# A change to a kernel

A Trainium2 kernel in Tile. Each change is traced through the code before it is run; then its result is given, and at the end why.

## The inputs

From the reference program:

~~~python
D_MODEL = 1024
BATCH = 1
SEQ = 1024
DEPTH = 2
GRID_W = 64
CTX_LEN = 256
D_MIX = D_MODEL
N_GROUPS = 4
GROUP_W = D_MIX // N_GROUPS
NA_HEADS = 4
NA_HEAD_DIM = GROUP_W // NA_HEADS
NA_WIN_R_MAX = 8
NA_WIN_C = 16
POOL_WINDOWS = (2, 4, 8, 16)
POOL_CH = GROUP_W // len(POOL_WINDOWS)
FNO_GROUPS = 4
FNO_CH = GROUP_W // FNO_GROUPS
MLA_HEADS = 4
MLA_NOPE = 64
MLA_ROPE = 32
MLA_V = GROUP_W // MLA_HEADS
MLA_Q_RANK = 256
MLA_KV_RANK = 128
ROPE_BASE = 10000.0
Q_BLOCK = 128
PROJ_SIZES = (GROUP_W, GROUP_W, GROUP_W, GROUP_W, GROUP_W, MLA_Q_RANK, MLA_KV_RANK, MLA_ROPE)
D_IN = 5 * GROUP_W + MLA_Q_RANK + MLA_KV_RANK + MLA_ROPE
N_EXPERTS = 16
EC_CAPACITY_FACTOR = 2
D_EXPERT = 1024
EPS = 1e-6
kernel_name = 'hybrid_diffusion_parallel_head_groups'
~~~

The reference program's inputs, by name, type and shape:

~~~text
x: float32 [1, 1024, 1024]
c: float32 [1, 1024]
ctx: float32 [1, 256, 1024]
c_ctx: float32 [1024]
ada_w: float32 [2, 1024, 6144]
ada_b: float32 [2, 6144]
norm1_g: float32 [2, 1024]
norm2_g: float32 [2, 1024]
w_in: float32 [2, 1024, 1696]
na_bias: float32 [2, 4, 15, 31]
pool_w: float32 [2, 4, 64, 64]
pool_scale: float32 [2, 256]
fno_w: float32 [2, 256, 256]
mla_q_norm: float32 [2, 256]
mla_w_uq: float32 [2, 256, 384]
mla_kv_norm: float32 [2, 128]
mla_w_uk: float32 [2, 128, 256]
mla_w_uv: float32 [2, 128, 256]
grp_norm: float32 [2, 4, 256]
w_out: float32 [2, 1024, 1024]
router_w: float32 [2, 1024, 16]
exp_w_gate: float32 [2, 16, 1024, 1024]
exp_w_up: float32 [2, 16, 1024, 1024]
exp_w_down: float32 [2, 16, 1024, 1024]
final_norm: float32 [1024]
~~~

## The kernel

This version passes the check below. Parts that the changes do not touch are left out, as marked.

~~~python
import itertools
import numpy as np
import concourse.bass as bass
import concourse.tile as tile
from concourse import mybir
from concourse.masks import make_identity
F32 = mybir.dt.float32
F32R = mybir.dt.float32r
I32 = mybir.dt.int32
U32 = mybir.dt.uint32
AF = mybir.ActivationFunctionType
ALU = mybir.AluOpType
AX = mybir.AxisListType
L = 1024
LC = 256
D = 1024
DEPTH = 2
NT = 8
NTC = 2
KT = 8
H = 4
NE = 16
CAP = 128
CAPC = 32
EPS = 1e-6
WIN_C = 16
NEG = -1e30
NWP = 6
NM = 4
# ... lines 30 to 35 stand in the diff
SMALL = ((16, 28), (64, 6), (256, 8), (512, 7))
MLA_SCALE = 96 ** -0.5
C_QA, C_KA, C_VA, C_PL, C_FL, C_QC = 0, 256, 512, 768, 1024, 1280
V_N1, V_N2, V_QN, V_KN, V_GN = 0, 8, 16, 18, 19
V_ROWS = 27
def f32(ap):
    return ap.bitcast(F32)
class Kernel:
    def __init__(self, nc, tc, a, dbg=None):
        self.nc, self.tc, self.a, self.dbg = nc, tc, a, dbg or {}
    def wpage(self, shape, dt=F32, name="wp"):
        return self.sb.tile(shape, dt, name=name, tag="wp", bufs=NWP)
    def half(self, shape, dt=F32, name="hp"):
        return self.sb.tile(shape, dt, name=name, tag="hp", bufs=NHP)
    def small(self, shape, dt=F32, name="sm"):
        n = int(np.prod(shape[1:]))
        size, bufs = next((z, b) for z, b in SMALL if n <= z)
        return self.sb.tile(shape, dt, name=name, tag=f"s{size}", bufs=bufs)
    def b1(self, shape, name="b1"):
        return self.ps.tile(shape, F32, name=name, tag="b1", bufs=8 - NM)
    def m1(self, shape, name="m1"):
        return self.ps.tile(shape, F32, name=name, tag="m1", bufs=NM)
    def split(self, hi, lo, src, scale=None, lo_on=None):
        if scale is None:
            self.nc.scalar.activation(hi, src, AF.Copy)
            (lo_on or self.nc.vector).tensor_tensor(lo, src, f32(hi), ALU.subtract)
        else:
            self.nc.scalar.activation(hi, src, AF.Copy, scale=scale)
            self.nc.vector.scalar_tensor_tensor(lo, src, scale, f32(hi), op0=ALU.mult, op1=ALU.subtract)
    def mm(self, out, l, r, start, stop):
        self.nc.tensor.matmul(out, l, r, start=start, stop=stop)
    def mm3(self, out, lh, ll, rh, rl, start, stop):
        self.mm(out, lh, rh, start, False)
        self.mm(out, lh, rl, False, False)
        self.mm(out, ll, rh, False, stop)
# ... lines 71 to 82 stand in the diff
        nc.vector.tensor_scalar(t, t, -0.5, 1.5, op0=ALU.mult, op1=ALU.add)
        nc.vector.tensor_tensor(out, r, t, ALU.mult)
    def sumsq(self, out, src, width):
        scr = self.scr
        self.nc.scalar.activation(scr[:, :width], src, AF.Square, accum_out=out)
    def brow(self, out, row, width):
        self.nc.sync.dma_start(out, bass.AP(tensor=row.tensor, offset=row.offset, ap=[[0, 128], [1, width]]))
    def setup(self):
        nc, a, cs = self.nc, self.a, self.cst
        self.scr = cs.tile([128, 1024], mybir.dt.bfloat16, name="scr")
        self.mhalf = cs.tile([128, 16], F32, name="mhalf")
        nc.gpsimd.memset(self.mhalf, -0.5)
        self.ident = cs.tile([128, 128], F32, name="ident")
        make_identity(nc, self.ident)
        self.ident2 = cs.tile([128, 64], F32, name="ident2")
        nc.vector.tensor_tensor(self.ident2, self.ident[:, :64], self.ident[:, 64:], ALU.add)
        rows = self.half([128, 128], name="vrows")
        nc.scalar.dma_start(rows, a["vrows"])
        p = self.b1([128, 128])
        self.tr(p, rows)
        self.vec = cs.tile([128, 128], F32, name="vec")
        nc.vector.tensor_copy(self.vec, p)
        self.cc = cs.tile([128, KT, 32], F32, name="cc")
        nc.vector.memset(self.cc, 0.0)
        o = DEPTH * V_ROWS
        for r in range(2):
# ... lines 109 to 116 left out
    def ada(self, i, r, ahead=0):
        nc, a = self.nc, self.a
        p, w = None, {}
        for s in range(KT + ahead):
            if s < KT:
                w[s] = [self.half([128, 1024], name="ada_w") for _ in range(2)]
# ... lines 123 to 138 left out
        nc.vector.tensor_tensor(m, p, b, ALU.add)
# ... lines 140 to 145 left out
    def mod_feature(self, i, m):
# ... lines 147 to 154 left out
        for c in range(2):
            nc.vector.tensor_scalar(f[:, c, 1], f[:, c, 1], 1.0, None, op0=ALU.add)
            nc.vector.tensor_tensor(f[:, c, 1], f[:, c, 1], g, ALU.mult)
# ... lines 158 to 160 left out
    def load_x(self, t):
        x = self.half([128, 1024], name="x")
        self.nc.sync.dma_start(x, self.xin[t * 128:(t + 1) * 128, :])
        return x
    def take_x(self, t):
        if t in self.early:
            return self.early.pop(t)
        if t not in self.xs:
            return self.load_x(t)
        nc, x = self.nc, self.xs.pop(t)
        place, yh, yl = self.extra
        for n in range(2):
# ... lines 173 to 176 left out
            nc.vector.tensor_tensor(x[:, s], p, x[:, s], ALU.add)
        return x
    def normed(self, t0, n):
        xn = []
        ss = self.small([128, 4], name="ss1")
        for t in range(n):
            x = self.take_x(t0 + t)
            self.sumsq(ss[:, t:t + 1], x, 1024)
            xn.append(x)
        r = self.small([128, 4], name="rs1")
        self.rstd(r[:, :n], ss[:, :n], n, 1024)
        for t in range(n):
            self.nc.vector.tensor_scalar(xn[t], xn[t], r[:, t:t + 1], None, op0=ALU.mult)
# ... lines 190 to 195 left out
    def norm1_start(self):
        xn = self.normed(0, 4)
        o = [self.half([128, 2, 512], name="xnT") for _ in range(4)]
        for k in range(KT):
# ... lines 200 to 202 left out
            else:
                self.nc.scalar.activation(dst, p, AF.Copy)
        return o
    def norm1(self, i, side, start, then):
        nc = self.nc
        f = self.modf[i]
        self.hT = [[self.half([128, 1024], F32R, name=f"hT{k}") for k in range(KT)],
                   [self.wpage([128, 2, 1024], F32R, name=f"hTl{k}") for k in range(4)]]
        self.hTc = [self.wpage([128, 8, 256], F32R, name=f"hTc{j}") for j in range(2)]
        for t0, n in GROUPS[i]:
            c = int(t0 >= NT)
            if t0 == 0 and start:
                src = lambda k: start[k // 2][:, k % 2]
            else:
                src = lambda k, xn=self.normed(t0, n): self.normed_T(xn, k)
            for k in range(KT):
                p = src(k)
                y = self.small([128, 512], name="yn")[:, :n * 128]
                nc.scalar.activation(y, p, AF.Identity, bias=f[:, c, 0, k:k + 1], scale=f[:, c, 1, k:k + 1])
# ... lines 222 to 226 left out
            else:
                next(side, None)
# ... lines 229 to 234 left out
    def proj_latent(self, i):
# ... lines 236 to 247 left out
        def tile(t):
# ... lines 249 to 256 left out
            nc.scalar.activation(q[:, t % 2], p[:, :384], AF.Copy)
            nc.vector.tensor_copy(kr[:, t % 2], p[:, 384:])
        return [(load if t == 0 else None, lambda t=t: tile(t)) for t in range(NT + NTC)]
    def proj_va(self, i):
# ... lines 261 to 282 left out
        return [(load if t == 0 else None, lambda t=t: pair(t)) for t in range(0, NT + NTC, 2)]
    def proj_feat(self, i, c0, put, putc):
# ... lines 285 to 294 left out
        def compute(m):
            hi, lo = w[m]
            p = [self.m1([128, 512], name="pF") for _ in range(2)]
# ... lines 298 to 301 left out
            for n in range(2):
                put(m, n * 512, p[n])
            if putc is not None:
# ... lines 305 to 309 left out
    def put_q(self, tiles, alloc):
        def put(m, t0, p):
            for h in (2 * m, 2 * m + 1):
                r, o = (slice(0, 64), slice(64, 128))[::1 - 2 * (h % 2)]
                if t0 == 0:
                    tiles[h] = alloc(h)
                q = tiles[h][:, t0:t0 + p.shape[1]]
                self.nc.scalar.activation(q[r], p[r], AF.Copy, scale=0.125)
                self.nc.vector.scalar_tensor_tensor(q[o], p[r], 0.125, f32(q[r]), op0=ALU.mult, op1=ALU.subtract)
        return put
    def put_k(self, tiles, alloc):
        nc = self.nc
        def put(m, t0, p):
            for h in (2 * m, 2 * m + 1):
                r, o = (slice(0, 64), slice(64, 128))[::1 - 2 * (h % 2)]
                if t0 == 0:
                    tiles[h] = alloc(h)
                hi, lo = [x[:, t0:t0 + p.shape[1]] for x in tiles[h]]
                nc.scalar.activation(hi[r], p[r], AF.Copy)
                nc.vector.tensor_tensor(lo[r], p[r], f32(hi[r]), ALU.subtract)
                nc.scalar.activation(hi[o], p[r], AF.Copy)
                nc.vector.tensor_copy(lo[o], lo[r])
        return put
# ... lines 333 to 338 left out
    def pool_weights(self, i):
# ... lines 340 to 347 left out
        nc.gpsimd.tensor_tensor(w, w, sc.rearrange("p (m f) -> p m f", m=2), ALU.mult)
        return w
    def pool_mix(self, w, us, n, out):
# ... lines 351 to 354 left out
        T = lambda o, x, y: nc.vector.tensor_tensor(o, x, y, ALU.add)
        for m, u in enumerate(us):
# ... lines 357 to 367 left out
            for s, r in ((b1, slice(0, 64)), (b2, hi)):
                nc.vector.scalar_tensor_tensor(o[r], s[r, 8:8 + n], self.pw[r, m, 0:1], u[r, 8:8 + n], op0=ALU.mult,
                                               op1=ALU.subtract)
                for e, lo in ((0, 0), (8, n - 8)):
                    t = self.small([128, 8], name="pled")
                    nc.vector.tensor_tensor(t[r], s[r, 8 + lo:16 + lo], self.pedge[r, m, e:e + 8], ALU.mult)
# ... lines 374 to 382 left out
    def fno_weights(self, i):
# ... lines 384 to 389 left out
        for k in range(2):
# ... lines 391 to 393 left out
            nc.scalar.activation(raw[:, k], p, AF.Copy)
# ... lines 395 to 398 left out
    def fourier(self, i, fl, out):
# ... lines 400 to 402 left out
        for m in range(2):
            nc.vector.tensor_reduce(xa[:, m], fl[m].rearrange("p (t s) -> p s t", s=2), axis=AX.X, op=ALU.add)
# ... lines 405 to 416 left out
        nc.vector.tensor_scalar(nyq, pn, 1.0 / 256, None, op0=ALU.mult)
        U = []
        for s, op in ((0, ALU.add), (1, ALU.subtract)):
# ... lines 420 to 442 left out
        cT = [self.half([128, 1024], name="cT") for _ in range(2)]
        for n in range(2):
# ... lines 445 to 461 left out
            nc.scalar.activation(fs, F[1], AF.Copy)
            j = int(n == 0)
            top = 1024 - 256 * n - j
            for f in range(2):
                nc.vector.tensor_tensor(cT[f][:, cols], F[0][:, f], fs[:, f], ALU.subtract)
                nc.vector.tensor_tensor(cT[f][:, top:768 - 256 * n:-1], F[0][:, f, j:], fs[:, f, j:], ALU.add)
            yield
        for f in range(2):
            nc.vector.tensor_copy(cT[f][:, 512:513], nyq[:, f:f + 1])
        self.untranspose(cT, NT, out)
        yield
    def fourier_ctx(self, i, fl, out):
# ... lines 474 to 490 left out
        cT = self.small([128, 2, 256], name="cTc")
        for f in range(2):
# ... lines 493 to 498 left out
            nc.vector.tensor_copy(cT[:, f], p)
        self.untranspose([cT[:, 0], cT[:, 1]], NTC, out)
    def untranspose(self, cT, n, out):
        for t in range(n):
            p = self.b1([128, 256], name="unT")
            for f in range(2):
                self.tr(p[:, f * 128:(f + 1) * 128], cT[f][:, t * 128:(t + 1) * 128])
            out(t, p)
    def pt_split(self, *args):
        for _ in self.pt_steps(*args):
            pass
    def pt_steps(self, hi, lo, P, nchunk):
        for c0 in range(0, nchunk, 4):
            n = min(4, nchunk - c0)
            p = self.b1([128, 4, 128], name="pT")
            for c in range(n):
                self.tr(p[:, c], P[:, (c0 + c) * 128:(c0 + c + 1) * 128])
            self.split(hi[:, c0:c0 + n], lo[:, c0:c0 + n], p[:, :n])
            yield
# ... lines 518 to 523 left out
    def heads_T(self, o2):
        oT = self.small([128, 256], name="oT")
        self.nc.scalar.activation(oT, o2, AF.Copy)
        return oT
    def inv_sums(self, sums):
        rs = self.small([128, 2], name="rr")
        self.nc.vector.tensor_reduce(rs, sums, axis=AX.X, op=ALU.add)
        self.nc.vector.reciprocal(rs, rs)
        return rs
    def put_heads(self, oT, rs, out):
# ... lines 534 to 537 left out
        for q in range(2):
            nc.scalar.activation(out(q), p[:, q], AF.Copy, scale=rs[:, q:q + 1])
    def pipeline(self, units, side=iter(())):
        n = len(units)
        E = mybir.EngineType
        with self.tc.manual_schedule(engines={E.PE, E.DVE, E.Activation}):
            for s in range(-1, n + 5):
# ... lines 545 to 551 left out
                while todo:
                    todo = [g for g in todo if next(g, self) is not self]
                if s >= 3 and s % 2 and s - 3 < n:
                    units[s - 3].values(0)
                if s >= 4 and not s % 2 and s - 4 < n:
                    units[s - 4].values(1)
                if s >= 5 and s % 2 and s - 5 < n:
                    units[s - 5].finish()
                next(side, None)
            for _ in side:
                pass
    def ctx_units(self, q, k, v, scale, out):
        nc, K = self.nc, self
        class Unit:
            def __init__(u, h, j, first):
                u.h, u.j, u.first = h, j, first or u
            def scores(u):
                u.S = K.b1([128, 256], name="Sc")
                qs = slice(u.j * 128, (u.j + 1) * 128)
                ls, rs = q(u.h), k(u.h)
                for n, (l, r) in enumerate(zip(ls, rs)):
# ... lines 573 to 575 left out
                if scale != 1.0:
                    nc.vector.tensor_scalar(u.nm, u.nm, scale, None, op0=ALU.mult)
                yield
            def exps(u):
                if u.j == 0:
                    u.sums = K.small([128, 2, 1], name="smA")
                u.P = K.small([128, 256], name="Pc")
                nc.scalar.activation(u.P, u.S, AF.Exp, bias=u.nm, scale=scale, accum_out=u.first.sums[:, u.j])
                yield
            def turn(u):
# ... lines 586 to 589 left out
                yield from K.pt_steps(u.first.pch[:, :, qq], u.first.pcl[:, :, qq], u.P, 2)
            def values(u, part):
                if part == 0:
                    u.o2 = K.b1([128, 256], name="oA")
                    u.rs = K.inv_sums(u.sums)
                K.pv1(u.o2, v(u.h)[part], u.pch[:, part], u.pcl[:, part], part == 0, part == 1)
                if part:
                    u.oT = K.heads_T(u.o2)
            def finish(u):
                K.put_heads(u.oT, u.rs, lambda j: out(u.h, j))
# ... lines 600 to 605 left out
    def bias_tables(self, i, h):
# ... lines 607 to 610 left out
        src = bass.AP(tensor=pad.tensor, offset=pad.offset + (i * H + h) * 15 * 128, ap=[[1, 64], [128, 15], [1, 64]])
        nc.sync.dma_start(raw[0:64, 0:15], src)
        nc.sync.dma_start(raw[64:128, 1:16], src)
        for _ in range(4):
            yield
        tt = self.wpage([128, 23, 64], name="tt")
        m = self.cmask[:, None, :].to_broadcast([128, 14, 64])
        nc.gpsimd.tensor_tensor(tt[:, 0:14], raw[:, 1:15, ::-1], m, ALU.add)
# ... lines 619 to 623 left out
    def units_a(self, i, out):
        nc, k = self.nc, self
        class Unit:
# ... lines 627 to 636 left out
            def scores(u):
# ... lines 638 to 641 left out
                u.P = k.half([128, 6 * 128 + 256], name="PA")
# ... lines 643 to 645 left out
                def window(j, S, c):
                    nc.vector.tensor_tensor_reduce(out=u.P[:, c], in0=S, in1=bias[:, c], op0=ALU.add, op1=ALU.max,
                                                   scale=1.0, scalar=-3e38, accum_out=mx[:, j:j + 1])
# ... lines 649 to 661 left out
            def exps(u):
                if u.q == 0:
                    u.sums = k.small([128, 2, 2], name="smA")
                w, P, sm = u.w, u.P, u.first.sums[:, u.q]
                if u.inner:
                    nc.gpsimd.memset(P[:, w:w + 64], 0.0)
                nc.scalar.activation(P[:, u.n * 128:u.n * 128 + 256], u.S[1][:, 256:], AF.Exp, bias=u.nm,
                                     accum_out=sm[:, 1:2])
                yield
                nc.scalar.activation(P[:, :w], P[:, :w], AF.Exp, bias=u.nm, accum_out=sm[:, 0:1])
                yield
            def turn(u):
                if u.q == 0:
                    u.pth, u.ptl = k.wpage([128, 8, 256], F32R, name="pth"), k.wpage([128, 8, 256], F32R, name="ptl")
# ... lines 676 to 682 left out
                yield from k.pt_steps(pth[:, 6:8, qq], ptl[:, 6:8, qq], u.P[:, u.n * 128:], 2)
                yield from k.pt_steps(pth[:, c0:c0 + u.n, qq], ptl[:, c0:c0 + u.n, qq], u.P, u.n)
            def values(u, part):
                ch = [(c, k.vA[(u.c_lo + c) // 2][:, (u.c_lo + c) % 2, u.h]) for c in range(6 if u.inner else 4)]
                ch += [(6 + c, k.vA[4][:, c, u.h]) for c in range(2)]
                n = len(ch) // 2
                if part == 0:
                    u.o2 = k.b1([128, 256], name="oA")
                    u.rs = k.inv_sums(u.sums)
                for j in range(part * n, part * n + n):
                    c, v = ch[j]
                    k.pv1(u.o2, v, u.pth[:, c], u.ptl[:, c], j == 0, j == len(ch) - 1)
                if part:
                    u.oT = k.heads_T(u.o2)
            def finish(u):
                k.put_heads(u.oT, u.rs, lambda q: out(u.h, 2 * u.g + q))
# ... lines 699 to 705 left out
    def rope(self, x, heads, t0, n):
        nc = self.nc
        for half in range(2):
# ... lines 709 to 713 left out
            nc.vector.tensor_tensor(t[0], v1, c, ALU.mult)
            nc.vector.tensor_tensor(t[1], v2, s, ALU.mult)
            nc.vector.tensor_tensor(t[2], v1, s, ALU.mult)
            nc.vector.tensor_tensor(t[3], v2, c, ALU.mult)
            nc.vector.tensor_tensor(v1, t[0], t[1], ALU.subtract)
            nc.vector.tensor_tensor(v2, t[2], t[3], ALU.add)
    def mla_prep(self, i, ctx_q):
# ... lines 721 to 735 left out
        for t0 in range(0, NT + NTC, 2):
            c = t0 == NT
            do_q = ctx_q or not c
            src, kr = self.tokD[t0 // 2]
            src = [src[:, t] for t in range(2)]
            if not c:
                self.rope(kr.rearrange("p t (h d) -> p t h d", h=1), 1, t0, 2)
            rows = [self.half([128, 1024], name="qkvr") for _ in range(2)]
            ss = self.small([128, 2, 2], name="ssD")
            for t in range(2):
                if do_q:
                    self.sumsq(ss[:, 0, t:t + 1], src[t][:, :256], 256)
                self.sumsq(ss[:, 1, t:t + 1], src[t][:, 256:], 128)
            rs = self.small([128, 2, 2], name="rsD")
            if do_q:
                self.rstd(rs[:, 0], ss[:, 0], 2, 256)
            self.rstd(rs[:, 1], ss[:, 1], 2, 128)
            for t in range(2):
                if do_q:
                    nc.vector.tensor_scalar(src[t][:, :256], src[t][:, :256], rs[:, 0, t:t + 1], None, op0=ALU.mult)
                nc.vector.tensor_scalar(src[t][:, 256:], src[t][:, 256:], rs[:, 1, t:t + 1], None, op0=ALU.mult)
            lq = self.half([128, 2, 2, 256], F32R, name="lTq") if do_q else None
            lk = self.small([128, 2, 256], F32R, name="lTkv")
            for kk in range(0 if do_q else 2, 3):
                p = self.b1([128, 256], name="lT")
                for t in range(2):
                    self.tr(p[:, t * 128:(t + 1) * 128], src[t][:, kk * 128:(kk + 1) * 128])
# ... lines 763 to 765 left out
            for t in range(2):
                cs = slice(t * 128, (t + 1) * 128)
                row = rows[t]
                if do_q:
# ... lines 770 to 772 left out
                    nc.scalar.activation(row[:, :384], p, AF.Copy)
# ... lines 774 to 778 left out
                nc.scalar.activation(kv[:, :, :64], p[:, :256].rearrange("p (h d) -> p h d", h=H), AF.Copy)
                nc.gpsimd.tensor_copy(kv[:, :, 64:], kr[:, t, None, :].to_broadcast([128, H, 32]))
                nc.scalar.activation(row[:, 768:], p[:, 256:], AF.Copy)
# ... lines 782 to 784 left out
    def head_T(self, hi, lo, src, c0):
        n = src.shape[1]
        p = self.b1([128, 512], name="hT4")
        for t in range(n):
            self.tr(p[:96, t * 128:(t + 1) * 128], src[:, t, c0:c0 + 96])
# ... lines 790 to 800 left out
    def heads(self, h):
        self.qT[h] = [self.half([128, 1024], F32R, name=f"qT{h}") for _ in range(2)]
        self.kT[h] = [self.half([128, 1024], F32R, name=f"kT{h}") for _ in range(2)]
        q, k = self.pair
        for j in range(2):
            cols = slice(512 * j, 512 * j + 512)
            for dst, src in ((self.kT[h], k[j]), (self.qT[h], q[j])):
                self.head_T(dst[0][:, cols], dst[1][:, cols], src, 96 * (h % 2))
                yield
    def prep_d(self, i, ctx_q):
# ... lines 811 to 814 left out
        nc.sync.dma_start(kc, self.rows(NT, 2, 384, 768))
        yield
        qc = None
        if ctx_q:
            qc = self.half([128, 2, 384], name="qc")
            nc.sync.dma_start(qc, self.rows(NT, 2, 0, 384))
# ... lines 821 to 826 left out
        yield from self.heads(0)
# ... lines 828 to 842 left out
    def units_d(self, i, out):
        nc, k, sc = self.nc, self, MLA_SCALE
        class Unit:
# ... lines 846 to 848 left out
            def scores(u):
# ... lines 850 to 864 left out
                nc.vector.tensor_scalar(u.nm, u.nm, sc, None, op0=ALU.mult)
                yield
            def exps(u):
# ... lines 868 to 870 left out
                u.P = k.half([128, 1024], name="PA")
                u.Pc = k.small([128, 256], name="Pc")
                for j, P in enumerate((u.P[:, :512], u.P[:, 512:], u.Pc)):
                    nc.scalar.activation(P, u.S[j], AF.Exp, bias=u.nm, scale=sc, accum_out=sm[:, j:j + 1])
                    yield
            def turn(u):
                if u.q == 0:
                    u.pth, u.ptl = k.wpage([128, 8, 256], F32R, name="pth"), k.wpage([128, 8, 256], F32R, name="ptl")
# ... lines 879 to 882 left out
                yield from k.pt_steps(f.pth[:, :, qq], f.ptl[:, :, qq], u.P, 8)
                yield from k.pt_steps(f.pch[:, :, qq], f.pcl[:, :, qq], u.Pc, 2)
            def values(u, part):
                if part == 0:
                    u.o2 = k.b1([128, 256], name="oA")
                    u.rs = k.inv_sums(u.sums)
                for c in range(5 * part, 5 * part + 5):
                    ph, pl = (u.pth[:, c], u.ptl[:, c]) if c < 8 else (u.pch[:, c - 8], u.pcl[:, c - 8])
                    k.pv1(u.o2, k.vD[c // 2][:, c % 2, u.h], ph, pl, c == 0, c == 9)
                if part:
                    u.oT = k.heads_T(u.o2)
            def finish(u):
                k.put_heads(u.oT, u.rs, lambda q: out(u.h, 2 * u.g + q))
                u.done(u.h, 2 * u.g + 1)
        units = []
        for h in range(H):
            for g in range(4):
                for q in range(2):
                    units.append(Unit(h, g, q, units[-1] if q else None))
        return units
    def load_wout(self, i, ahead=2):
        self.wo = []
        raw = {}
        for s in range(KT + ahead):
            if s < KT:
                raw[s] = self.half([128, 1024], name="wor")
                self.nc.sync.dma_start(raw[s], self.a["w_out"][i, s * 128:(s + 1) * 128, :])
            k = s - ahead
            if k >= 0:
                hi = self.half([128, 1024], F32R, name="woh")
                lo = self.half([128, 1024], F32R, name="wol")
                o = i * V_ROWS + V_GN + k
                r = raw.pop(k)
                self.nc.gpsimd.tensor_scalar(r, r, self.vec[:, o:o + 1], None, op0=ALU.mult)
# ... lines 917 to 922 stand in the diff
        nc.gpsimd.memset(rw, 0.0)
        nc.sync.dma_start(rw[:, :, :16], a["router_w"][i].rearrange("(k p) e -> p k e", p=128))
# ... lines 925 to 931 stand in the diff
            self.mod_row(b2, i, 3, c)
            self.mod_row(a2, i, 4, c)
            g2 = self.half([128, 1024], name="g2")
# ... lines 935 to 969 stand in the diff
            late = t >= n * 2 - 2
            (nc.vector if late else nc.gpsimd).tensor_tensor(x, x, mg, ALU.add)
            nc.sync.dma_start(self.xacc[row, :], x)
# ... lines 973 to 979 stand in the diff
            for k4 in range(2):
                tp = self.b1([128, 4, 128], name="h2p")
                for k in range(4):
                    self.tr(tp[:, k], mg[:, (4 * k4 + k) * 128:(4 * k4 + k + 1) * 128])
# ... lines 984 to 997 stand in the diff
                for _ in range(ROUNDS):
                    next(side, None)
            self.router(rw, h2T, self.affTc if P == 4 else affT[:, P // 2, (P % 2) * 256:(P % 2) * 256 + 256])
            if P in (1, 3):
                for _ in side:
                    pass
                side = self.topk(affT[:, P // 2], CAP, P // 2)
        if i + 1 < DEPTH:
            for _ in self.ada(i + 1, 0, ahead=2):
                next(side, None)
        for _ in side:
            pass
    def router(self, rw, h2T, dst):
        nc = self.nc
        p = self.b1([128, 256], name="lg")
        for k in range(KT):
            s = 32 * (k % 4)
            nc.tensor.matmul(p[s:s + 32], rw[:, k], h2T[:, k], start=(k < 4), stop=(k >= 4), tile_position=(0, s))
        part = self.small([128, 256], name="lpart")
        nc.scalar.activation(part, p, AF.Copy)
        lg = self.b1([128, 2, 16], name="lgs")
        for j in range(2):
            self.mm(lg[:, j], part[:, j * 128:(j + 1) * 128], self.rsel, True, True)
        mx = self.small([128, 2], name="lmx")
        nc.vector.tensor_reduce(mx, lg, axis=AX.X, op=ALU.max)
        e = self.small([128, 2, 16], name="lex")
        nc.vector.tensor_tensor(e, lg, mx[:, :, None].to_broadcast([128, 2, 16]), ALU.subtract)
        nc.scalar.activation(e, e, AF.Exp)
        nc.vector.tensor_reduce(mx, e, axis=AX.X, op=ALU.add)
        nc.vector.reciprocal(mx, mx)
        nc.vector.tensor_tensor(e, e, mx[:, :, None].to_broadcast([128, 2, 16]), ALU.mult)
# ... lines 1029 to 1031 left out
        nc.scalar.activation(dst, p[:16], AF.Copy)
# ... lines 1033 to 1061 left out
    def choose(self):
# ... lines 1063 to 1067 left out
        nc.vector.tensor_scalar(i1, i1, float(L // 2), None, op0=ALU.add)
        d = self.small([16, CAP], name="chd")
        nc.vector.tensor_tensor(d, i0, ri, ALU.subtract)
        nc.vector.tensor_tensor(d, d, m, ALU.mult)
        nc.vector.tensor_tensor(d, d, ri, ALU.add)
        nc.vector.tensor_tensor(m, v0, r1, ALU.max)
        return self.columns(m, d)
    def choose_ctx(self):
        nc = self.nc
        for _ in self.topk(self.affTc, CAPC, 2):
            pass
# ... lines 1079 to 1081 left out
        for j in range(4):
            s = slice(32 * j, 32 * j + 32)
            nc.vector.tensor_scalar(fi[:, s], f0, 4.0, float(4 * L + j), op0=ALU.mult, op1=ALU.add)
            nc.vector.tensor_copy(vals[:, s], v)
        return self.columns(vals, fi)
    def moe(self, i, with_ctx):
        nc, a = self.nc, self.a
        last = i == DEPTH - 1
        def weights():
# ... lines 1091 to 1096 left out
            for n, w in enumerate(order):
                for k2 in range(4):
                    raw = self.wpage([128, 2, 1024], name="ewr")
# ... lines 1100 to 1106 left out
        ready = [next(stream) for _ in range(AHEAD[i])]
# ... lines 1108 to 1132 left out
        def prep_x(st):
            sh, sl = [self.half([128, 8, 128], F32R, name="xs") for _ in range(2)]
            self.pt_split(sh, sl, st["xg"], 8)
# ... lines 1136 to 1138 left out
        def gemm(xT, xc, pc):
            p = [self.m1([128, 512], name="moeP") for _ in range(2)]
            sh, sl = xT
            late = []
            for k in range(KT):
                hi, lo, raw = ready.pop(0)
                late.append((k, raw))
# ... lines 1146 to 1148 left out
                if xc is not None and len(late) == CXB:
                    for kk, r in late:
# ... lines 1151 to 1154 left out
                    late = []
                ready.extend(itertools.islice(stream, 1))
            return p
        def gate_up(e, st, nxt):
# ... lines 1159 to 1164 left out
            if nxt is not None:
                prep_x(nxt)
            pu = gemm(st["x"], xc, cx[:, 1] if with_ctx else None)
            for n in range(2):
                s = slice(n * 512, (n + 1) * 512)
                nc.vector.tensor_tensor(g[:, s], pu[n], g[:, s], ALU.mult)
            st["g"] = g
            if with_ctx:
                gc = self.small([128, 256], name="egc")
                nc.scalar.activation(gc, cx[:, 0], AF.Silu)
                nc.vector.tensor_tensor(gc, cx[:, 1], gc, ALU.mult)
                st["gc"] = gc
        def prep_h(st):
            hh, hl = [self.half([128, 8, 128], F32R, name="ehs") for _ in range(2)]
            self.pt_split(hh, hl, st["g"], 8)
# ... lines 1180 to 1182 left out
        def down(e, st):
# ... lines 1184 to 1186 left out
            for n in range(2):
                s = slice(n * 512, (n + 1) * 512)
                nc.vector.scalar_tensor_tensor(y[:, s], p[n], gal[:, e:e + 1], gt2[:, s], op0=ALU.mult, op1=ALU.mult)
            if e == NE - 1:
                yh, yl = [self.half([128, 1024], F32R, name="eyp") for _ in range(2)]
# ... lines 1192 to 1195 left out
            if e < NE - 1 or not last:
                nc.gpsimd.indirect_dma_start(out=self.xacc, in_=y, in_offset=None, compute_op=ALU.add,
                                             out_offset=bass.IndirectOffsetOnAxis(ap=idl[:, e:e + 1], axis=0))
            if with_ctx:
                yc = self.small([128, 256], name="eyc")
                nc.vector.scalar_tensor_tensor(yc, cx, gac[:, e:e + 1], gt2q, op0=ALU.mult, op1=ALU.mult)
                nc.gpsimd.indirect_dma_start(out=xq, out_offset=bass.IndirectOffsetOnAxis(ap=idc[:, e:e + 1], axis=0),
                                             in_=yc, in_offset=None, compute_op=ALU.add)
        cur, prev = gather(0), None
        prep_x(cur)
        for e in range(NE):
# ... lines 1207 to 1213 left out
            if prev is not None:
# ... lines 1215 to 1217 left out
        self.xin = self.xacc
        self.xs = {t: self.load_x(t) for t in range(NT)}
# ... lines 1220 to 1227 left out
    def final(self):
# ... lines 1229 to 1231 left out
        tiles = {}
        for t0 in range(0, NT + 2, 2):
            if t0 < NT:
                ss = self.small([128, 2], name="ss1")
                tiles[t0] = ss, [self.take_x(t0 + t) for t in range(2)]
                for t in range(2):
                    self.sumsq(ss[:, t:t + 1], tiles[t0][1][t], 1024)
            if t0:
                ss, xs = tiles.pop(t0 - 2)
                r = self.small([128, 2], name="rs1")
                self.rstd(r, ss, 2, 1024)
                for t, x in enumerate(xs):
                    if t == 0:
                        nc.vector.scalar_tensor_tensor(x, x, r[:, :1], fn, op0=ALU.mult, op1=ALU.mult)
                    else:
                        nc.scalar.activation(x, x, AF.Copy, scale=r[:, 1:])
                        nc.gpsimd.tensor_tensor(x, x, fn, ALU.mult)
                    nc.sync.dma_start(a["out"][(t0 - 2 + t) * 128:(t0 - 1 + t) * 128, :], x)
    def tap(self, name, fn):
        if name in self.dbg:
            fn(self.dbg[name])
    def layer(self, i, stop=None):
        nc, a = self.nc, self.a
        last = i == DEPTH - 1
        rows = L if last else L + LC
        self.xacc = self.dr.tile([rows, D], F32, name=f"xacc{i}")
        self.hrow = self.dr.tile([rows, D], F32, name=f"hrow{i}")
        self.cat = self.dr.tile([rows, D], F32, name=f"cat{i}")
        def keep(g, t0):
            def put(t, p):
                o = self.small([128, 256], name="og")
                nc.scalar.activation(o, p, AF.Copy)
                r0 = (t0 + t) * 128
                nc.sync.dma_start(self.cat[r0:r0 + 128, g * 256:(g + 1) * 256], o)
            return put
        def keep_heads(g, t0, n, one=False):
            o = {}
            per = 8 if one else min(n, 4)
            def put(h, t):
                j = t // per
                if j not in o:
                    o[j] = (self.wpage if one else self.half if n > 2 else self.small)([128, per, 256], name="oh")
                return o[j][:, t % per, h * 64:(h + 1) * 64]
            def done(h, t):
                if h == H - 1 and t % 2:
# ... lines 1277 to 1282 stand in the diff
        if i == 0:
            start = self.norm1_start()
            chunks[0][0]()
            for _ in self.ada(0, 0):
                pass
            self.tables()
        ada = (x for r in (1, 2) for x in self.ada(i, r, ahead=2))
        self.norm1(i, ada, start, chunks[0][0] if i else lambda: None)
        cp = nc.scalar.activation
        fl, pu, puc = {}, {}, {}
        flc = None if last else self.small([128, 2, 256], name="flc")
        def put_fl(m, t0, p):
            if t0 == 0:
                fl[m] = self.half([128, 1024], name="fl")
            cp(fl[m][:, t0:t0 + 512], p, AF.Copy)
        def put_pl(m, t0, p):
            if t0 == 0:
                pu[m] = self.pool_buf(L)
            cp(pu[m][:, 8 + t0:8 + t0 + 512], p, AF.Copy)
        def put_plc(m, t0, p):
            puc[m] = self.pool_buf(LC)
            cp(puc[m][:, 8:8 + LC], p, AF.Copy)
        qa, ka, qac, kac = {}, {}, {}, {}
        kept = {}
        def kc_alloc(h):
            if h % 2 == 0:
                kept["k"] = self.half([128, 2, 2, 256], F32R, name="kAc")
# ... lines 1310 to 1317 left out
        chunks += self.proj_feat(i, C_FL, put_fl, ctx(lambda m, t0, p: cp(flc[:, m], p, AF.Copy)))
# ... lines 1319 to 1322 left out
        def four():
            self.fw = self.fno_weights(i)
            yield
            yield from self.fourier(i, fl, keep(2, 0))
            if not last:
                self.fourier_ctx(i, flc, keep(2, NT))
            yield
        def pool():
            pw = self.pool_weights(i)
            yield
            yield from self.pool_mix(pw, [pu[0], pu[1]], L, keep(1, 0))
            if not last:
                yield from self.pool_mix(pw, [puc[0], puc[1]], LC, keep(1, NT))
        mla, fo, po = self.mla_prep(i, not last), four(), pool()
        side = {1: mla, 2: mla, 4: mla, 6: mla, 8: mla, 9: mla, 10: fo, 11: fo, 12: fo, 14: fo, 15: fo, 16: fo, 17: po,
                18: po, 19: po, 20: po}
        for n, (_, compute) in enumerate(chunks):
# ... lines 1340 to 1342 left out
            next(ada, None)
            if n in side:
                next(side[n], None)
        for g in (ada, mla, fo, po):
            for _ in g:
                pass
        self.qA, self.kA, self.kAc = qa, ka, kac
        self.mixers(i, last, keep_heads, qac)
        for g, nm in enumerate("abcd"):
            self.tap(f"{nm}{i}", lambda d: nc.sync.dma_start(d, self.cat[:L, g * 256:(g + 1) * 256]))
            if not last:
                self.tap(f"{nm}c{i}", lambda d: nc.sync.dma_start(d, self.cat[L:, g * 256:(g + 1) * 256]))
# ... lines 1355 to 1359 left out
        if stop == "merge":
            return
        self.moe(i, not last)
        self.tap(f"x2_{i}", lambda d: nc.sync.dma_start(d, self.xacc[:d.shape[0]]))
    def mixers(self, i, last, keep_heads, qc):
        self.tabs = {}
        units = []
        def add(make, put_done):
            put, done = put_done
            start = len(units)
            for u in make(put):
                u.done = done
                units.append(u)
            return start
        if not last:
            add(lambda put: self.ctx_units(lambda h: (qc[h],) * 2, lambda h: self.kAc[h],
                                           lambda h: [self.vA[4][:, c, h] for c in range(2)], 1.0, put),
                keep_heads(0, NT, NTC))
        a0 = add(lambda put: self.units_a(i, put), keep_heads(0, 0, NT))
        d0 = len(units)
        if not last:
            def q(h):
                x = self.qTc[h // 2][:96, h % 2]
                return x[:, 0], x[:, 0], x[:, 1]
            def k(h):
                x = self.kTc[h // 2][:96, h % 2]
# ... lines 1386 to 1392 stand in the diff
            self.load_pair(h2)
            yield
# ... lines 1395 to 1401 stand in the diff
            while s < len(units) + 5 or live:
                live += [g for t, g in side if max(t, 0) == s]
                for g in list(live):
                    if next(g, self) is self:
                        live.remove(g)
                s += 1
                yield
        self.pipeline(units, steps())
    def run(self, stop=None):
        tc = self.tc
        with tc.tile_pool(name="cst", bufs=1) as self.cst, tc.tile_pool(name="sb", bufs=1) as self.sb, \
                tc.tile_pool(name="ps", bufs=1, space=bass.MemoryType.PSUM) as self.ps, \
                tc.tile_pool(name="dr", bufs=1, space=bass.MemoryType.DRAM) as self.dr:
            self.modf = {}
            self.mods = [self.dr.tile([2, 6 * D], F32, name=f"mods{i}") for i in range(DEPTH)]
            self.xin, self.xs, self.early = self.a["x"], {}, {}
            for t in range(4):
                self.early[t] = self.load_x(t)
            self.setup()
            for i in range(DEPTH):
                self.layer(i, stop if stop and stop[1] is None else (stop[0] if stop and stop[1] == i else None))
                if stop and stop[1] == i:
                    return
            self.final()
def constants():
    t = np.arange(L)
# ... lines 1428 to 1431 left out
    tiles = lambda x: x.reshape(8, 128, 16).transpose(1, 0, 2).reshape(128, 128)
    tab = [tiles(np.cos(ang)), tiles(np.sin(ang))]
# ... lines 1434 to 1454 left out
    ch = np.zeros((128, 2, 128))
    for s, f in enumerate((np.cos, np.sin)):
        for b in range(2):
            ch[64 * b:64 * b + 64, s, 64 * b:64 * b + 64] = f(a64)
    k["k_chan"] = ch
# ... lines 1460 to 1472 left out
def arrays_of(inputs):
    f = {n: np.ascontiguousarray(v) for n, v in inputs.items()}
    pad = np.zeros((DEPTH, H, 15, 128), np.float32)
    pad[:, :, :, 48:79] = f.pop("na_bias")[:, :, :, ::-1]
    f["na_pad"] = pad
    f["x"] = np.concatenate([f["x"][0], f.pop("ctx")[0]])
# ... lines 1479 to 1490 left out
def kernel(**inputs):
    import concourse.bacc as bacc
    from concourse.bass_utils import run_bass_kernel_spmd
# ... lines 1494 to 1501 left out
~~~

## The check

Each version is built for the chip and then run in the instruction-level simulator with its race detector on. The run must end, and the outputs must be finite and agree with the reference within bounds. A version can fail by a data race, a semaphore race, a deadlock, NaN or inf, wrong values, a read of memory that it has not written, or a refusal by the build. The simulator fills memory that was never written with NaN and refuses most reads of bytes that still belong to an earlier tile. Tile gives a tile its slot at its first write; tiles of one tag take their slots in the order in which the code first writes them, while other ready work may be reordered; a deadlock over slots is found when the kernel is built. The race detector takes semaphore waits and drains, with what follows from them, as order. Queue order serves between TensorE's matmuls and transposes, except in the row-tile case below; on another engine it does not order a compute instruction's write after an earlier compute instruction's read, whatever the distance. It also counts as data races, when nothing orders them, two engines on one PSUM bank and 32-partition quadrant, reads included; two matmuls from different row tiles of one tiling mode into one bank and quadrant; and two Pool instructions in which different Q7 cores both read or both write the same 16 partitions, the cores being counted from each operand's start partition. A wait on an engine's compute instruction covers its earlier compute instructions. Most reads of SBUF or PSUM bytes last written under another tensor's name are refused, padding included.

## Change 1, to the kernel above

~~~diff
--- before.py
+++ after.py
@@ -30,6 +30,9 @@
 WOUT = 20
 AHEAD = (4, 12)
 ROUNDS = 4
+LAG = 4
+LAG2 = 2
+LATEPOOL = True
 GROUPS = ((0, 4), (4, 4), (8, 2)), ((0, 2), (2, 2), (4, 4), (8, 2))
 CXB = 4
 NHP = 31
@@ -71,12 +74,17 @@
     def tr(self, out, src):
         p = src.shape[0]
         self.nc.tensor.transpose(out, src, self.ident[:p, :p])
-    def rstd(self, out, ss, n, width):
+    def rstd(self, out, ss, n, width, pool=False):
         nc = self.nc
         v = self.small([128, 16], name="rs_v")[:, :n]
         nc.vector.tensor_scalar(v, ss, 1.0 / width, EPS, op0=ALU.mult, op1=ALU.add)
         r = self.small([128, 16], name="rs_r")[:, :n]
-        nc.gpsimd.tensor_tensor(r, v, self.mhalf[:, :n], ALU.pow)
+        if pool:
+            nc.gpsimd.tensor_tensor(r, v, self.mhalf[:, :n], ALU.pow)
+        else:
+            s = self.small([128, 16], name="rs_s")[:, :n]
+            nc.scalar.activation(s, v, AF.Sqrt)
+            nc.vector.reciprocal(r, s)
         t = self.small([128, 16], name="rs_t")[:, :n]
         nc.vector.tensor_tensor(t, r, r, ALU.mult)
         nc.vector.tensor_tensor(t, t, v, ALU.mult)
@@ -917,6 +925,41 @@
                 self.split(hi, lo, r, lo_on=self.nc.gpsimd)
                 self.wo.append((hi, lo))
             yield
+    def prep(self, P, d=None):
+        nc = self.nc
+        ct = self.wpage([128, 2, 1024], name="ct")
+        w = 768 if d else 1024
+        nc.sync.dma_start(ct[:, :, :w], self.cat[2 * P * 128:(2 * P + 2) * 128, :w].rearrange("(t p) f -> p t f", p=128))
+        if d:
+            for _ in range(LAG):
+                yield
+        ss = self.small([128, 2, 4], name="ssM")
+        src = [[ct[:, t, g * 256:(g + 1) * 256] for g in range(4)] for t in range(2)]
+        for t in range(2):
+            for g in range(w // 256):
+                self.sumsq(ss[:, t, g:g + 1], src[t][g], 256)
+        if d:
+            for _ in range(LAG2):
+                yield
+            o = next(iter(d.values()))
+            for t in range(2):
+                src[t][3] = o[:, t]
+                self.sumsq(ss[:, t, 3:], src[t][3], 256)
+        rs = self.small([128, 2, 4], name="rsM")
+        self.rstd(rs.rearrange("p a b -> p (a b)"), ss.rearrange("p a b -> p (a b)"), 8, 256, d is not None)
+        for t in range(2):
+            for g in range(4):
+                v = ct[:, t, g * 256:(g + 1) * 256]
+                if d:
+                    nc.vector.tensor_scalar(v, src[t][g], rs[:, t, g:g + 1], None, op0=ALU.mult)
+                else:
+                    nc.scalar.activation(v, v, AF.Copy, scale=rs[:, t, g:g + 1])
+            self.cT[2 * P + t] = [self.half([128, 8, 128], F32R, name="cT") for _ in range(2)]
+            yield from self.pt_steps(*self.cT[2 * P + t], ct[:, t], 8)
+        for t in range(2):
+            x = self.wpage([128, 2, 1024], name="xm")
+            nc.sync.dma_start(x[:, 0], self.xin[(2 * P + t) * 128:(2 * P + t + 1) * 128, :])
+            self.xm[2 * P + t] = x
     def merge(self, i, with_ctx):
         nc, a = self.nc, self.a
         rw = self.small([128, KT, 32], name="rw")
@@ -925,7 +968,7 @@
         affT = self.half([16, 2, L // 2], name="affT")
         self.top = {}
         self.affTc = self.small([16, LC], name="affTc")
-        vecs, cT, xs = {}, {}, {}
+        vecs = {}
         def vectors(c):
             gt1, a2, b2 = [self.half([128, 1024], name=nm) for nm in ("gt1", "a2", "b2v")]
             self.mod_row(gt1, i, 2, c)
@@ -935,35 +978,17 @@
             self.brow(g2, a["norm2_g"][i], 1024)
             nc.vector.scalar_tensor_tensor(a2, a2, 1.0, g2, op0=ALU.add, op1=ALU.mult)
             vecs[c] = gt1, a2, b2
-        def prep(P):
-            ct = self.wpage([128, 2, 1024], name="ct")
-            nc.sync.dma_start(ct, self.cat[2 * P * 128:(2 * P + 2) * 128].rearrange("(t p) f -> p t f", p=128))
-            ss = self.small([128, 2, 4], name="ssM")
-            for t in range(2):
-                for g in range(4):
-                    self.sumsq(ss[:, t, g:g + 1], ct[:, t, g * 256:(g + 1) * 256], 256)
-            rs = self.small([128, 2, 4], name="rsM")
-            self.rstd(rs.rearrange("p a b -> p (a b)"), ss.rearrange("p a b -> p (a b)"), 8, 256)
-            for t in range(2):
-                for g in range(4):
-                    v = ct[:, t, g * 256:(g + 1) * 256]
-                    nc.scalar.activation(v, v, AF.Copy, scale=rs[:, t, g:g + 1])
-                cT[2 * P + t] = [self.half([128, 8, 128], F32R, name="cT") for _ in range(2)]
-                self.pt_split(*cT[2 * P + t], ct[:, t], 8)
-                x = self.wpage([128, 2, 1024], name="xm")
-                nc.sync.dma_start(x[:, 0], self.xin[(2 * P + t) * 128:(2 * P + t + 1) * 128, :])
-                xs[2 * P + t] = x
         def mix(t, h2T):
             gt1, a2, b2 = vecs[int(t >= NT)]
             row = slice(t * 128, (t + 1) * 128)
             p = [self.m1([128, 512], name="mixp") for _ in range(2)]
-            ch, cl = cT.pop(t)
+            ch, cl = self.cT.pop(t)
             for k in range(KT):
                 for m in range(2):
                     ws = slice(m * 512, (m + 1) * 512)
                     self.mm3(p[m], ch[:, k], cl[:, k], self.wo[k][0][:, ws], self.wo[k][1][:, ws], k == 0,
                              k == KT - 1)
-            x, mg = [xs[t][:, j] for j in range(2)]
+            x, mg = [self.xm[t][:, j] for j in range(2)]
             for m in range(2):
                 ws = slice(m * 512, (m + 1) * 512)
                 nc.vector.tensor_tensor(mg[:, ws], p[m], gt1[:, ws], ALU.mult)
@@ -973,7 +998,7 @@
             s2 = self.small([128, 1], name="ss1")
             self.sumsq(s2, x, 1024)
             r2 = self.small([128, 1], name="rs1")
-            self.rstd(r2, s2, 1, 1024)
+            self.rstd(r2, s2, 1, 1024, LATEPOOL and late)
             nc.vector.scalar_tensor_tensor(mg, x, r2, a2, op0=ALU.mult, op1=ALU.mult)
             (nc.vector if late else nc.gpsimd).tensor_tensor(mg, mg, b2, ALU.add)
             nc.sync.dma_start(self.hrow[row, :], mg)
@@ -984,14 +1009,14 @@
                 s = slice((t % 2) * 128, (t % 2) * 128 + 128)
                 nc.scalar.activation(h2T[:, 4 * k4:4 * k4 + 4, s], tp, AF.Copy)
         n = 5 if with_ctx else 4
-        prep(0)
         vectors(0)
         side = iter(())
         for P in range(n):
             if P + 1 < n:
                 if P + 1 == 4:
                     vectors(1)
-                prep(P + 1)
+                for _ in self.prep(P + 1):
+                    pass
             h2T = self.wpage([128, 8, 256], name="h2T")
             for t in (2 * P, 2 * P + 1):
                 mix(t, h2T)
@@ -1277,6 +1302,7 @@
                     r0 = (t0 + t - 1) * 128
                     nc.sync.dma_start(self.cat[r0:r0 + 256, g * 256:(g + 1) * 256].rearrange("(t p) f -> p t f", p=128),
                                       o[t // per][:, t % per - 1:t % per + 1])
+            put.tiles = o
             return put, done
         start = None
         chunks = self.proj_latent(i)
@@ -1386,7 +1412,8 @@
                 return x[:, 0], x[:, 1], x[:, 0]
             add(lambda put: self.ctx_units(q, k, lambda h: [self.vD[4][:, c, h] for c in range(2)], MLA_SCALE, put),
                 keep_heads(3, NT, NTC))
-        d1 = add(lambda put: self.units_d(i, put), keep_heads(3, 0, NT, True))
+        keep_d = keep_heads(3, 0, NT, True)
+        d1 = add(lambda put: self.units_d(i, put), keep_d)
         for _ in self.bias_tables(i, 0):
             pass
         def pair(h2):
@@ -1395,7 +1422,8 @@
         side = [(a0 + 8 * h - 9, self.bias_tables(i, h)) for h in range(1, H)]
         side += [(d0 - 18, self.prep_d(i, not last)), (d1 + 6, pair(1))]
         side += [(d1 + 8 * h - 6, self.heads(h)) for h in range(1, H)]
-        side += [(d1 + WOUT, self.load_wout(i))]
+        self.cT, self.xm = {}, {}
+        side += [(d1 + WOUT, self.load_wout(i)), (d1 + 29 - LAG - LAG2, self.prep(0, keep_d[0].tiles))]
         def steps():
             s = 0
             live = []
~~~

### Trace

1. The hunks, in order.
 - Constants `LAG = 4`, `LAG2 = 2`, `LATEPOOL = True`.
 - `rstd` gains `pool`. The default path becomes ScalarE `Sqrt` plus VectorE `reciprocal`, with a new small tile `rs_s` (tag s16, 28 slots).
 - New method `prep(P, d)`: wp tile `ct`, smalls `ssM` and `rsM`, half pairs `cT`, wp tiles `xm`; it is a generator. With `d` it loads 768 columns and takes group 3 from an SBUF tile.
 - `merge`: the locals `cT` and `xs` go, and the nested `prep` goes.
 - `mix` uses `self.cT` and `self.xm`. Its `rstd` gets `LATEPOOL and late`.
 - The call `prep(0)` is removed from `merge`; later ones are drained by `for _ in self.prep(P + 1)`.
 - `keep_heads` exposes `put.tiles = o`.
 - `mixers` keeps `keep_d`, creates `self.cT` and `self.xm`, and adds `(d1 + 29 - LAG - LAG2, self.prep(0, keep_d[0].tiles))` to `side`.

2. `rstd`. `v` is mean square plus EPS and is positive; `Sqrt` on ScalarE is followed by the VectorE `reciprocal`. The Trainium skill's ScalarE page advises a reciprocal and a square root instead of `Rsqrt`, and gives measured sqrt error of at most 58 ULP on [1,2). The following lines `t*r*r*v`, `-0.5*t+1.5`, `r*t` are one Newton step, which removes that error. Operands are SBUF fp32 of width `n`, legal on both engines. In s16 four tiles instead of three go through 28 slots per call, each released within the call. Closed.

3. `prep(0, ...)`, the dictionary. Is `d` empty, and so falsy, when the body begins? The body begins at the first `next`, not at the call. `o[0]` is created by `put` at the first `finish` of a D unit, pipeline step `d1+5`. The first `next` comes at side step `d1+23`, so `o` holds key 0 and `if d:` is true. `per = 8 if one`, so `o[0]` is one wp tile `[128, 8, 256]` for all eight row tiles and all four heads; `o[:, t]` is 256 wide.

4. `prep(0)`, the load. It reads `cat[0:256, :768]`. Those columns belong to groups a, b and c. Group a finishes at `a0+31+5` or so, before `d1+22`; b and c were drained by `for g in (ada, mla, fo, po)`. DRAM tiles are tracked by Tile. The fourth quarter of `ct` is written first by the later `tensor_scalar` into `v` for g=3, before the transposes in `pt_steps`. No unwritten read of `ct`.

5. `prep(0)`, the group 3 read: are all four heads of row tiles 0 and 1 in `o[0]` when `self.sumsq(ss[:, t, 3:], src[t][3], 256)` is traced? First the writer. `units_d` lists h, then g, then q, so the unit of h=3, g=0, q=0 is `d1 + 24`. In `pipeline`, `finish` runs under `s >= 5 and s % 2 and s - 5 < n` on `units[s - 5]`. The unit counts ahead of D are whole pairs, so `d1` is even, and even indices are the q=0 units that own `o2` and `rs`. `units[d1+24].finish()` is therefore called at pipeline step `s = d1+29`; `put_heads` then writes `out(3, 0)` and `out(3, 1)`, that is columns 192:256 of `o[0][:, 0]` and `o[0][:, 1]`. No other line writes these columns.

6. Next the reader's step. `pipeline` loops `for s in range(-1, n + 5)` and calls `next(side, None)` once, at the end of each body. `steps()` starts its own counter at `s = 0` on its first call, which is pipeline step -1. So side step k runs at the end of pipeline step k-1.
 `prep(0)` enters `live` at side step `d1+23`, and `next(g, self)` advances it once per step:
 - `d1+23`: the DMA, first LAG yield.
 - `d1+24`, `d1+25`, `d1+26`: the other three LAG yields.
 - `d1+27`: six `sumsq` calls, first LAG2 yield.
 - `d1+28`: second LAG2 yield.
 - `d1+29`: `o = next(iter(d.values()))` and the two `sumsq` of `o[:, 0]` and `o[:, 1]`.
 Side step `d1+29` is pipeline step `d1+28`. With `d1 = 32` in the last layer, the read is issued at pipeline step 60 and the write of head 3 at step 61.

7. Could something earlier fill those columns? At step `d1+28` (even), of the `values` and `finish` calls, only `values(1)` of unit `d1+24` runs, which ends in `heads_T(u.o2)`; that produces `oT`, not `o[0]`. The last `finish` before is at `d1+27`, of unit `d1+22`, which is h=2, g=3, row tiles 6 and 7. So head 3 is absent for every row tile. Lines 545 to 551 of `pipeline` are left out; the printed `values` and `finish` calls and the single printed `next(side, None)` fix both steps unless those lines also advance `side`.

8. What the read meets. Tile derives dependencies from the order of tracing, so the `sumsq` depends on heads 0 to 2, and the later `put_heads` write becomes a write after that read. Nothing makes the read wait for a write not yet traced. The tile has its slot since `d1+5`, so the bytes at columns 192:256 are whatever the wp slot held before. Tag wp has 6 slots that have been cycled by weights, `hT` low parts and `pth`/`ptl` tiles, so these bytes belong to an earlier tile. The simulator refuses such a read.

9. Remaining places. `mix`: `self.cT.pop(t)` and `self.xm[t]` find tiles 0 and 1 from `prep(0)` and the rest from `self.prep(P + 1)`; `xm` column 1 is written as `mg` before it is read. `rstd(..., LATEPOOL and late)` takes the old Pool path for the last pair, with `mhalf[:, :1]`. In `prep` without `d`, `src[t][3]` is a slice of the loaded `ct`, which then has all 1024 columns.

10. Slots. Over steps `d1+22` on, wp holds `oh`, `ct`, the `pth`/`ptl` pairs and, at the end of `prep(0)`, its two `xm` tiles: `oh`, `ct` and two pairs are six. Whether `vD` or `load_wout` adds to it is in left-out lines for `vD`; `load_wout` uses halves. A slot deadlock in the build cannot be settled from the printed lines, and no printed line shows a cycle.

11. Weighing. The early read in steps 5 to 8 is fixed by program order, so it is present on every schedule; the slot question is only possible. In layer 0 the `sumsq` of group 3 in `prep(0)` is expected to read head 3's columns of the `oh` tile one pipeline step before they are written, and the run should be refused there.

Verdict before the run: it reads memory that it has not written, or goes out of bounds (chance of passing: 9 in 100).

### Result

The version read memory that it had not written, or went out of bounds.

~~~text
RuntimeError: Attempt to read data for sbuf tensor oh_5536 (id: 810) accessed memory that's potentially conflicting with
  - pth_5220 (line 50, 
~~~

## Trying a fix

Steps 5 to 8 found this fault. `oh_5536` is the D-group tile `o[0]`; `pth_5220` is an earlier tile of tag wp whose bytes still fill columns 192:256. The message is cut after "line 50". A repair must put the read after `finish` at pipeline step `d1+29`, so at side step `d1+30`.

~~~diff
--- before.py
+++ after.py
@@ -1424,5 +1424,5 @@
         side += [(d1 + 8 * h - 6, self.heads(h)) for h in range(1, H)]
         self.cT, self.xm = {}, {}
-        side += [(d1 + WOUT, self.load_wout(i)), (d1 + 29 - LAG - LAG2, self.prep(0, keep_d[0].tiles))]
+        side += [(d1 + WOUT, self.load_wout(i)), (d1 + 30 - LAG - LAG2, self.prep(0, keep_d[0].tiles))]
         def steps():
             s = 0
~~~

`prep(0)` now enters at side step `d1+24` and reads group 3 at side step `d1+30`, the end of pipeline step `d1+29`, after `put_heads` was traced, so Tile makes the read wait. At which pipeline steps the wp pairs are first written, and so whether the order of `ct` and `xm` among them stays, rests on left-out lines. Slot counts in tags wp and hp rest partly on left-out lines; the failed version did get through the build. Chance of passing: 87 in 100.

The patched version passed the check.

The run bears out the step count: with the reader one side step later the check passes; the patched version was not run on a chip. This cures the fault, since Tile now sees head 3's write first, and it gives up one pipeline step of the overlap of `prep(0)` with the D units. The message names no column, so 192:256 is inferred from the code. Side step `d1+30` is the first that puts the read after head 3's write, not the only one: a later step would also put it after the write. The place of `ct` and `xm` among the wp pairs rested on left-out lines of `pipeline`; the try left it open. No other printed place needs mending.

## Why change 1 failed

The check refuses most reads of bytes that still belong to an earlier tile, this one among them, and Tile orders a read only after writes already traced. Before the change, `merge` called `prep(0)` after the pipeline had ended and took group 3 from `self.cat`, so every write came first.

A chip would be harmed (not run): by program order both `sumsq` calls and the `tensor_scalar` of row tile 0 take stale head 3 values.

The trace in hindsight. Steps 5 to 8 decided it, and their counts hold. Step 8 left the earlier owner open among weights, `hT` low parts and `pth`/`ptl` tiles; the message names it as a `pth`. Step 10's slot doubt is settled for both versions: the failing one got past the build to a read in the simulator, and the patched version passed. Step 7 rested on the left-out lines of `pipeline` not advancing `side`, and both results agree with that.

To carry over. When a side generator reads a tile that the main pipeline fills piece by piece, count both step counters from their own starting values and compare the read with the last write of the pieces that it reads, not with the tile's first write.
